# A change to a kernel

A Trainium2 kernel in Tile for eight cores. Each change is traced through the code before it is run; then its result is given, and at the end why.

## The inputs

From the reference program:

~~~python
D_MODEL = 2048
BATCH = 1
SEQ = 256
DEPTH = 2
N_MIXERS = 2
N_ATTN_LAYERS = (DEPTH + 1) // 2
N_REC_LAYERS = DEPTH // 2
N_HEADS = 16
HEAD_DIM = D_MODEL // N_HEADS
MOBA_BLOCK = 256
MOBA_TOPK = 3
Q_CHUNK = 32
NUM_BUCKETS = 32
MAX_DISTANCE = 4096
D_RNN = D_MODEL
N_GATE_BLOCKS = 16
GATE_BLOCK = D_RNN // N_GATE_BLOCKS
CONV_WIDTH = 4
LRU_C = 8.0
D_FF = 4 * D_MODEL
EPS = 1e-6
kernel_name = "moba_rglru_interleaved_trunk"
_drawn_inputs = setup_float32
def setup_float32(seed: int = 0) -> dict:
    key = jax.random.key(0)
    ks = jax.random.split(key, 20)
    f32 = jnp.float32
    nrm = lambda k, shape, s: jax.random.normal(k, shape, f32) * s
    u = jax.random.uniform(ks[13], (N_REC_LAYERS, D_RNN), f32, 0.9, 0.999)
    a0 = u ** (1.0 / LRU_C)
    lam = jnp.log(a0) - jnp.log1p(-a0)
    return {
        "x": nrm(ks[0], (BATCH, SEQ, D_MODEL), 1.0),
        "rel_bias": nrm(ks[1], (NUM_BUCKETS, N_HEADS), 0.5),
        "mix_norm": 1.0 + nrm(ks[2], (DEPTH, D_MODEL), 0.02),
        "mlp_norm": 1.0 + nrm(ks[3], (DEPTH, D_MODEL), 0.02),
        "final_norm": 1.0 + nrm(ks[4], (D_MODEL,), 0.02),
        "attn_w_qkv": nrm(ks[5], (N_ATTN_LAYERS, D_MODEL, 3 * N_HEADS * HEAD_DIM), D_MODEL ** -0.5),
        "attn_w_o": nrm(ks[6], (N_ATTN_LAYERS, N_HEADS * HEAD_DIM, D_MODEL), D_MODEL ** -0.5),
        "rec_w_in": nrm(ks[7], (N_REC_LAYERS, D_MODEL, 2 * D_RNN), D_MODEL ** -0.5),
        "rec_conv_w": nrm(ks[8], (N_REC_LAYERS, CONV_WIDTH, D_RNN), CONV_WIDTH ** -0.5),
        "rec_conv_b": nrm(ks[9], (N_REC_LAYERS, D_RNN), 0.01),
        "rec_w_rg": nrm(ks[10], (N_REC_LAYERS, N_GATE_BLOCKS, GATE_BLOCK, GATE_BLOCK), GATE_BLOCK ** -0.5),
        "rec_b_rg": nrm(ks[11], (N_REC_LAYERS, D_RNN), 0.01),
        "rec_w_ig": nrm(ks[12], (N_REC_LAYERS, N_GATE_BLOCKS, GATE_BLOCK, GATE_BLOCK), GATE_BLOCK ** -0.5),
        "rec_b_ig": nrm(ks[14], (N_REC_LAYERS, D_RNN), 0.01),
        "rec_lambda": lam,
        "rec_w_out": nrm(ks[15], (N_REC_LAYERS, D_RNN, D_MODEL), D_RNN ** -0.5),
        "mlp_w1": nrm(ks[16], (DEPTH, D_MODEL, D_FF), D_MODEL ** -0.5),
        "mlp_w2": nrm(ks[17], (DEPTH, D_FF, D_MODEL), D_FF ** -0.5),
    }
def setup_float32(seed=0):
    import zlib
    import numpy as np
    out = dict(_drawn_inputs(seed))
    spreads = {}
    factors = {'mix_norm': 3.576,
     'final_norm': 23.732,
     'rec_conv_b': 19.404,
     'rec_b_rg': 169.377,
     'rec_b_ig': 31.142,
     'mlp_norm': 5.136}
    for name, (base, spread) in spreads.items():
        noise = np.random.default_rng([zlib.crc32(name.encode()), seed]).standard_normal(out[name].shape)
        drawn = base * np.exp(spread * noise) if base else spread * noise
        out[name] = __import__('jax').numpy.asarray(drawn.astype(out[name].dtype))
    for name, factor in factors.items():
        out[name] = (out[name] * factor).astype(out[name].dtype)
    return out
def setup_inputs():
    return {k: jnp.asarray(v).astype(jnp.bfloat16) for k, v in setup_float32(0).items()}
~~~

## The kernel

This version passes the check below.

~~~python
import math
import ml_dtypes
import numpy as np
import concourse.bass as bass
import concourse.tile as tile
from concourse import mybir
BF = mybir.dt.bfloat16
F32 = mybir.dt.float32
ALU = mybir.AluOpType
ACTF = mybir.ActivationFunctionType
AX = mybir.AxisListType
ET = mybir.EngineType
G = [list(range(8))]
ALL8 = ("core_a", "core_b", "hbm")
EPS = 1e-6
D = 2048
T = 128
SCALE = 128.0 ** -0.5
BUCKET_START = [0, 1, 2, 3, 4, 5, 6, 7, 8, 9, 10, 11, 12, 13, 14, 15, 16, 23, 32, 46, 64, 91, 128, 182, 256]
def input_shard_spec():
    return {
        "rel_bias": (None, ALL8),
        "mlp_norm": (None, ALL8),
        "final_norm": (ALL8,),
        "attn_w_o": (None, None, ALL8),
        "rec_conv_w": (None, None, ALL8),
        "rec_conv_b": (None, ALL8),
        "rec_w_rg": (None, ALL8, None, None),
        "rec_b_rg": (None, ALL8),
        "rec_w_ig": (None, ALL8, None, None),
        "rec_b_ig": (None, ALL8),
        "rec_lambda": (None, ALL8),
        "rec_w_out": (None, None, ALL8),
        "mlp_w1": (None, None, ALL8),
    }
def bucket_rows():
    e = np.zeros((33, 384), np.float32)
    for i in range(384):
        dist = 255 - i
        if dist >= 0:
            b = max(j for j in range(24) if BUCKET_START[j] <= dist)
            e[b, i] = 1.0
        else:
            e[32, i] = -1e30
    return e.astype(ml_dtypes.bfloat16)
def kernel(tc, ins, outs):
    nc = tc.nc
    from contextlib import ExitStack
    with ExitStack() as es:
        cst = es.enter_context(tc.tile_pool(name="cst", bufs=1))
        wp = es.enter_context(tc.tile_pool(name="wp", bufs=1))
        ap = es.enter_context(tc.tile_pool(name="ap", bufs=1))
        rp = es.enter_context(tc.tile_pool(name="rp", bufs=1))
        pp = es.enter_context(tc.tile_pool(name="pp", bufs=4, space=bass.MemoryType.PSUM))
        dp = es.enter_context(tc.tile_pool(name="dp", bufs=1, space=bass.MemoryType.DRAM))
        es.enter_context(tc.manual_schedule(engines={ET.PE, ET.SP, ET.DVE, ET.Activation, ET.Pool}))
        body(nc, tc, ins, outs, cst, wp, ap, rp, pp, dp)
def body(nc, tc, ins, outs, cst, wp, ap, rp, pp, dp):
    V, S, PE, P = nc.vector, nc.scalar, nc.tensor, nc.gpsimd
    def bank(dt=F32, n=512, tag="b"):
        return pp.tile([128, n], dt, tag=tag, bufs=4, name="bank_" + tag)
    def bc(a, shape, axis):
        return a.unsqueeze(axis).to_broadcast(shape)
    issued = []
    def after(i, name):
        tc.add_manual_dep(
            i.ins, name, mybir.DependencyInfo(mybir.DependencyClass.Sync, mybir.DependencyReason.DATA), reason="order"
        )
    def wdma(out, in_, window=4):
        i = nc.sync.dma_start(out, in_)
        if len(issued) >= window:
            after(i, issued[-window].ins.name)
        issued.append(i)
        return i
    todo = []
    gate_ins = {}
    def pump(n, gate=None):
        for f in todo[:n]:
            i = f()
            if gate is not None:
                after(i, gate.ins.name)
                gate = None
        del todo[:n]
    def later(out, in_, window=4):
        todo.append(lambda: wdma(out, in_, window))
    x = ins["x"]
    idt = cst.tile([128, 256], BF, name="idt")
    identc = nc.inline_tensor(np.concatenate([np.eye(128), np.eye(128)[::-1]], 1).astype(ml_dtypes.bfloat16), name="idents")
    pid = nc.sync.partition_id()
    vec = cst.tile([16, 128], BF, name="vec")
    vecb = cst.tile([16, 128], BF, name="vecb")
    xin = [rp.tile([128, D], BF, tag="k8", bufs=4, name="xin%d" % c) for c in range(2)]
    for h in range(2):
        S.dma_start(xin[0][:, h * 1024:(h + 1) * 1024], x[0, 0:T, h * 1024:(h + 1) * 1024])
        if h == 0:
            S.dma_start(idt[:], identc[:, :])
            S.dma_start(vec[0:16, :], ins["mix_norm"][0, :].rearrange("(b c) -> b c", c=128))
    ones_b = cst.tile([128, 128], BF, name="ones_b")
    V.memset(ones_b[:], 1.0)
    def warm(n):
        ps = bank()
        for _ in range(n):
            PE.matmul(ps[:, 0:128], ones_b[:], ones_b[:], start=True, stop=True)
    P.dma_start(vecb[0:4, :], ins["mlp_norm"].rearrange("l (b c) -> (l b) c", c=128))
    P.dma_start(vecb[4:12, :], ins["rec_conv_w"].rearrange("o j (b c) -> (o j b) c", c=128))
    P.dma_start(vecb[12:14, :], ins["rec_conv_b"].rearrange("o (b c) -> (o b) c", c=128))
    P.dma_start(vecb[14:16, :], ins["rec_lambda"].rearrange("o (b c) -> (o b) c", c=128))
    rel = cst.tile([33, 2], BF, name="rel")
    V.memset(rel[:], 1.0)
    S.dma_start(rel[0:32, :], ins["rel_bias"][:, :])
    erow = cst.tile([33, 384], BF, name="erow")
    econst = nc.inline_tensor(bucket_rows(), name="bucket_rows")
    S.dma_start(erow[:], econst[:, :])
    ident, anti = idt[:, 0:128], idt[:, 128:256]
    identf = cst.tile([128, 128], F32, name="identf")
    V.tensor_copy(identf[:], ident)
    ones_f = cst.tile([128, 128], F32, name="ones_f")
    V.memset(ones_f[:], 1.0)
    mhalf = cst.tile([128, 1], F32, name="mhalf")
    V.memset(mhalf[:], -0.5)
    tiny = cst.tile([128, 1], F32, name="tiny")
    V.memset(tiny[:], 1e-30)
    epsc = cst.tile([128, 1], F32, name="epsc")
    V.memset(epsc[:], EPS)
    bpad = cst.tile([128, 512], BF, name="bpad")
    V.memset(bpad[:], 0.0)
    P.dma_start(bpad[0:1, 0:256], ins["rec_b_rg"][:, :])
    P.dma_start(bpad[0:1, 256:512], ins["rec_b_ig"][:, :])
    gfin = cst.tile([128, 256], BF, name="gfin")
    wqkv = []
    src = ins["attn_w_qkv"][0].rearrange("(kb p) (t c) -> kb p t c", p=128, t=3)
    for k in range(16):
        if k == 4:
            wdma(xin[1][:], x[0, T:2 * T, :], window=7)
        if k % 2 == 0:
            t2 = wp.tile([128, 2, 768], BF, tag="wA%d" % (k // 2), name="wqkv%d" % k)
        t = t2[:, k % 2, :].rearrange("p (t c) -> p t c", t=3)
        gate_ins["wqkv%d" % k] = wdma(t, src[k][:, :, bass.ds(pid * 256, 256)], window=7)
        wqkv.append(t)
    xs = ap.tile([128, 2, 256], BF, name="xs")
    wdma(xs[:], x[0].rearrange("(c p) d -> p c d", p=128)[:, :, bass.ds(pid * 256, 256)])
    vec2 = cst.tile([2, 128], BF, name="vec2")
    nc.sync.dma_start(vec2[:], ins["mix_norm"][1, bass.ds(pid * 256, 256)].rearrange("(b c) -> b c", c=128))
    def load_sq(name, key, window=4, parts=1):
        r = []
        s = ins[key][0].rearrange("(kb p) c -> p kb c", p=128)
        for k in range(4):
            t = wp.tile([128, 4, 256], BF, tag="sq%d" % k, name="%s%d" % (name, k))
            for q in range(parts):
                n = 4 // parts
                later(t[:, q * n:q * n + n, :], s[:, 4 * k + q * n:4 * k + q * n + n, :], window)
            r += [t[:, j, :] for j in range(4)]
        return r
    def load_w1(l, window=4, parts=1):
        r = {}
        sv = ins["mlp_w1"][l].rearrange("(kb p) c -> p kb c", p=128)
        n = 2 // parts
        for h in range(2):
            for k in range(8):
                t = wp.tile([128, 2, 512], BF, tag="w1_%d_%d" % (h, k), name="w1_%d_%d_%d" % (l, h, k))
                for q in range(parts):
                    later(t[:, q * n:q * n + n, :], sv[:, 2 * k + q * n:2 * k + q * n + n, h * 512:(h + 1) * 512],
                          window)
                r[h, 2 * k], r[h, 2 * k + 1] = t[:, 0, :], t[:, 1, :]
        return r
    def load_w2_rows():
        r = {}
        for h in range(2):
            for k in range(8):
                t = wp.tile([128, 1024], BF, tag="w2_%d_%d" % (h, k), name="w2r_%d_%d" % (h, k))
                for q in range(2):
                    later(t[:, q * 512:(q + 1) * 512], ins["mlp_w2"][
                        0, bass.ds(pid * 1024 + k * 128, 128), h * 1024 + q * 512:h * 1024 + (q + 1) * 512], 8)
                r[k, h] = t
        return r
    def load_w2_cols():
        r = {}
        sv = ins["mlp_w2"][1].rearrange("(r h j p) c -> h r p j c", r=8, h=2, j=4, p=128)
        for h in range(2):
            for k in range(8):
                t = wp.tile([128, 4, 256], BF, tag="w2_%d_%d" % (h, k), name="w2c_%d_%d" % (h, k))
                for q in range(2):
                    later(t[:, 2 * q:2 * q + 2, :], sv[h, k][:, 2 * q:2 * q + 2, bass.ds(pid * 256, 256)], 4 + h)
                for j in range(4):
                    r[h, k, j] = t[:, j, :]
        return r
    def load_win():
        r = []
        s = ins["rec_w_in"][0].rearrange("(kb two p) (t c) -> kb t p two c", p=128, t=2, two=2)
        for k in range(8):
            t = wp.tile([128, 2, 768], BF, tag="wA%d" % k, name="win%d" % k)
            tv = t[:, :, 0:512].rearrange("p two (t c) -> p two t c", t=2)
            for h in range(2):
                later(tv[:, :, h, :], s[k, h][:, :, bass.ds(pid * 256, 256)], 6)
            r += [tv[:, 0], tv[:, 1]]
        return r
    wo = load_sq("wo", "attn_w_o")
    w1 = [load_w1(0), None]
    w2r = load_w2_rows()
    win = load_win()
    later(gfin[:], ins["final_norm"][:].partition_broadcast(128), 5)
    wgate = wp.tile([128, 4, 128], BF, name="wgate")
    later(wgate[:, 0:2, :], ins["rec_w_rg"][0].rearrange("n c d -> c n d"), 3)
    later(wgate[:, 2:4, :], ins["rec_w_ig"][0].rearrange("n c d -> c n d"), 3)
    wout = load_sq("wout", "rec_w_out", 5, 2)
    w1[1] = load_w1(1, 4, 2)
    w2c = load_w2_cols()
    pump(8)
    vt = cst.tile([128, 36], F32, name="vt")
    gx0, gl0, gl1, gm1 = vt[:, 0:16], vt[:, 16:18], vt[:, 18:20], vt[:, 32:34]
    convb, lam = vt[:, 28:30], vt[:, 30:32]
    def vec_cols(lo, hi, src):
        vp = bank(BF, 1024)
        n = hi - lo
        PE.transpose(vp[:, 0:n], src, ident[0:n, 0:n])
        V.tensor_copy(vt[:, lo:hi], vp[:, 0:n])
    rtok, xT = [], []
    ssx = [cst.tile([128, 1], F32, name="ssx%d" % c) for c in range(2)]
    def x_in(c):
        xt = rp.tile([128, 16, T], BF, tag="recv%d" % c, bufs=2, name="xT%d" % c)
        for h in range(2):
            tp = bank(BF, 1024)
            for j in range(8):
                b = h * 8 + j
                PE.transpose(tp[:, j * 128:(j + 1) * 128], xin[c][:, b * 128:(b + 1) * 128], ident)
            if c == 0 and h == 0:
                vec_cols(0, 16, vec[0:16, :])
            V.tensor_tensor(
                xt[:, h * 8:h * 8 + 8, :],
                tp[:].rearrange("p (j t) -> p j t", t=T),
                bc(gx0[:, h * 8:h * 8 + 8], [128, 8, T], 2),
                op=ALU.mult,
            )
        xT.append(xt)
        sq = rp.tile([128, D], BF, tag="k8", bufs=4, name="sqx")
        S.activation(sq[:], xin[c][:], ACTF.Square, accum_out=ssx[c][:])
    def stats_x(c):
        rt = ap.tile([128, 1], F32, name="rtok%d" % c)
        V.tensor_scalar(rt[:], ssx[c][:], 1.0 / D, EPS, op0=ALU.mult, op1=ALU.add)
        P.tensor_tensor(rt[:], rt[:], mhalf[:], op=ALU.pow)
        rtok.append(rt)
    warm(24)
    x_in(0)
    warm(8)
    def bcast_row(col, name):
        dg = rp.tile([128, 128], F32, tag="dg", bufs=2, name="dg")
        V.tensor_scalar(dg[:], identf[:], col, None, op0=ALU.mult)
        ps = bank()
        PE.matmul(ps[:, 0:T], ones_f[:], dg[:], start=True, stop=True)
        return ps[:, 0:T]
    btoe = cst.tile([128, 2, 256], BF, name="btoe")
    def relpos():
        bp = bank()
        PE.matmul(bp[0:2, 0:384], rel[:], erow[:], start=True, stop=True)
        brow = cst.tile([2, 384], BF, name="brow")
        V.tensor_copy(brow[:], bp[0:2, 0:384])
        bdram = dp.tile([2, 384], BF, name="bdram")
        P.dma_start(bdram[:], brow[:])
        return bdram
    def relpos_load(bdram):
        bsrc = bdram[:]
        i = P.dma_start(btoe[:], bass.AP(bsrc.tensor, bsrc.offset, [[1, 128], [384, 2], [1, 256]]))
        after(i, gate_ins["wqkv13"].ins.name)
    def lam_consts():
        V.tensor_scalar(la[:], lam, -1.0, None, op0=ALU.mult)
        V.tensor_tensor(la[:], la[:], lam, op=ALU.max)
        S.activation(e[:], la[:], ACTF.Exp, scale=-1.0)
        V.tensor_scalar(w[:], e[:], 1.0, None, op0=ALU.add)
        V.tensor_scalar(dd[:], w[:], -1.0, None, op0=ALU.add)
        V.tensor_scalar(m[:], dd[:], 0.0, None, op0=ALU.is_equal)
        S.activation(ln[:], w[:], ACTF.Ln)
        S.activation(junk[:], tiny[:], ACTF.Tanh)
        V.tensor_tensor(ln[:], ln[:], m[:], op=ALU.add)
        V.tensor_tensor(dd[:], dd[:], m[:], op=ALU.add)
        V.reciprocal(dd[:], dd[:])
        V.tensor_tensor(ln[:], ln[:], dd[:], op=ALU.mult)
        V.tensor_tensor(e[:], e[:], ln[:], op=ALU.mult)
        V.tensor_scalar(c4[:], lam, 0.0, None, op0=ALU.min)
        V.tensor_tensor(c4[:], c4[:], e[:], op=ALU.subtract)
        V.tensor_scalar(c4[:], c4[:], 4.0, None, op0=ALU.mult)
    junk = cst.tile([128, 1], F32, name="junk")
    la, e, w, dd, m, ln, c4 = [cst.tile([128, 2], F32, name="lam%d" % i) for i in range(7)]
    rr = []
    def make_rr(c):
        ps = bcast_row(rtok[c][:], "r")
        r2 = rp.tile([128, 2, T], F32, tag="rg%d" % c, bufs=1, name="rr%d" % c)
        S.activation(r2[:, 0, :], ps, ACTF.Copy, scale=SCALE)
        S.activation(r2[:, 1, :], ps, ACTF.Copy)
        rr.append(r2)
    qkp, vps, qk, vv = [None, None], [None, None], [None, None], [None, None]
    def qkv_step(k, c):
        if k == 0:
            qkp[c], vps[c] = bank(tag="a"), bank(tag="a")
        for n in range(4):
            PE.matmul(
                qkp[c][:, n * 128:(n + 1) * 128],
                wqkv[k][:, n // 2, (n % 2) * 128:(n % 2 + 1) * 128],
                xT[c][:, k, :],
                start=(k == 0 and n == 0), stop=(k == 15), skip_group_check=True,
            )
        PE.matmul(vps[c][:, 0:256], xT[c][:, k, :], wqkv[k][:, 2, :], start=(k == 0), stop=(k == 15))
    def qkv_out(c):
        t = ap.tile([128, 2, 2, T], BF, name="qk%d" % c)
        V.tensor_tensor(
            t[:], qkp[c][:].rearrange("p (a h t) -> p a h t", a=2, h=2),
            bc(rr[c][:], [128, 2, 2, T], 2), op=ALU.mult,
        )
        qk[c] = t
        t = ap.tile([128, 256], BF, name="v%d" % c)
        S.activation(t[:], vps[c][:, 0:256], ACTF.Copy, scale=rtok[c][:])
        vv[c] = t
    xr = ap.tile([128, 2, 3 + 2 * T], BF, name="xr")
    cdiag = cst.tile([128, 8, 128], BF, name="cdiag")
    for k in range(16):
        qkv_step(k, 0)
        if k == 0:
            bdram = relpos()
        if k == 1:
            stats_x(0)
        if k == 3:
            x_in(1)
        if k == 5:
            vec_cols(16, 32, vecb[:])
            V.memset(xr[:, :, 0:3], 0.0)
            stats_x(1)
            relpos_load(bdram)
        if k == 8:
            make_rr(0)
        if k in (11, 13):
            qkv_step((k - 11) // 2, 1)
    qkv_out(0)
    class Group:
        n, block = 0, None
    def open_group(tiles, sems):
        close_group()
        outs_ = []
        for t in tiles:
            outs_ += [t[:, 0], t[:, 1]] if len(t.shape) == 4 else [t[:]]
        Group.block = tc.collective(replica_groups=G, shared_outs=outs_, sems=sems, stream="g%d" % Group.n)
        Group.cc = Group.block.__enter__()
        Group.left = list(Group.cc.sems)
        Group.n += 1
    def close_group():
        if Group.block is not None:
            assert not Group.left
            Group.block.__exit__(None, None, None)
            Group.block = None
    def exchange(dst, src, rearrange=None, repeat="R p f -> S p R f"):
        cc, sem = Group.cc, Group.left.pop(0)
        kw = dict(rearrange=rearrange) if rearrange else dict(repeat=repeat)
        inc = cc.remote_dma_broadcast_einops(dst, src, remote_sem=sem, **kw)
        cc.wait_inc(sem, inc, acquire=[dst])
    def recv_tile(c, name):
        return rp.tile([128, 2, 8, T], BF, tag="recv%d" % c, bufs=2, name=name)
    EVEN_ODD = list(range(0, 16, 2)) + list(range(1, 16, 2))
    def ss_tile(c):
        return rp.tile([128, 8, 1], F32, tag="ssall%d" % c, bufs=2, name="ssall")
    def scores(c):
        kw = T * (c + 1)
        sp = bank()
        spv = sp[:].rearrange("p (h k) -> p h k", h=2)
        for h in range(2):
            PE.matmul(spv[:, h, 0:kw], anti, btoe[:, h, 256 - kw:256], start=(h == 0), stop=False, skip_group_check=True)
            for kc in range(c + 1):
                PE.matmul(spv[:, h, kc * T:(kc + 1) * T], qk[c][:, 0, h, :], qk[kc][:, 1, h, :],
                          start=False, stop=True, skip_group_check=True)
        nmax = rp.tile([128, 2], F32, tag="nmax", bufs=2, name="nmax")
        V.tensor_reduce(nmax[:], spv[:, :, 0:kw], axis=AX.X, op=ALU.max, negate=True)
        pt = rp.tile([128, 2, 256], BF, tag="p", bufs=2, name="p")
        sm = rp.tile([128, 2], F32, tag="sm", bufs=2, name="sm")
        for h in range(2):
            S.activation(pt[:, h, 0:kw], spv[:, h, 0:kw], ACTF.Exp, bias=nmax[:, h:h + 1], accum_out=sm[:, h:h + 1])
        rs = rp.tile([128, 2], F32, tag="rs", bufs=2, name="rs")
        V.reciprocal(rs[:], sm[:])
        for h in range(2):
            V.tensor_scalar(pt[:, h, 0:kw], pt[:, h, 0:kw], rs[:, h:h + 1], None, op0=ALU.mult)
        return pt
    def p_transpose(c, pt):
        ptp = bank(BF, 1024)
        for h in range(2):
            for kc in range(c + 1):
                i = h * (c + 1) + kc
                PE.transpose(ptp[:, i * T:(i + 1) * T], pt[:, h, kc * T:(kc + 1) * T], ident)
        n = 2 * (c + 1) * T
        pT = rp.tile([128, 512], BF, tag="pT", bufs=1, name="pT")
        V.tensor_copy(pT[:, 0:n], ptp[:, 0:n])
        return pT
    def attend(c, pT, dst):
        for h in range(2):
            op = bank()
            for kc in range(c + 1):
                i = h * (c + 1) + kc
                PE.matmul(op[:, 0:T], vv[kc][:, h * 128:(h + 1) * 128], pT[:, i * T:(i + 1) * T],
                          start=(kc == 0), stop=(kc == c))
            o = rp.tile([128, T], BF, tag="o", bufs=4, name="o")
            gate_ins["o%d" % c] = S.copy(o[:], op[:, 0:T])
            exchange(dst[:, h], o[:])
    for k in range(2, 4):
        qkv_step(k, 1)
    pA = scores(0)
    for k in range(4, 9):
        qkv_step(k, 1)
    pA = p_transpose(0, pA)
    for k in range(9, 10):
        qkv_step(k, 1)
    oT = [recv_tile(c, "oT%d" % c) for c in range(2)]
    x1 = [recv_tile(0, "x1_0"), None]
    open_group([oT[0], x1[0], oT[1]], 6)
    attend(0, pA, oT[0])
    make_rr(1)
    for k in range(10, 16):
        qkv_step(k, 1)
    qkv_out(1)
    pump(3, gate_ins["o0"])
    res = []
    xsp = bank(BF, 1024)
    for c in range(2):
        for j in range(2):
            PE.transpose(xsp[:, (c * 2 + j) * T:(c * 2 + j + 1) * T], xs[:, c, j * 128:(j + 1) * 128], ident)
    for c in range(2):
        t = ap.tile([128, 2, T], F32, name="res%d" % c)
        V.tensor_copy(t[:].rearrange("p j t -> p (j t)"), xsp[:, c * 256:(c + 1) * 256])
        res.append(t)
    vec_cols(32, 34, vec2[:])
    def prep(c, g):
        rg = rp.tile([128, 2, T], F32, tag="rg%d" % c, bufs=1, name="rg")
        V.tensor_tensor(rg[:], res[c][:], bc(g, [128, 2, T], 2), op=ALU.mult)
        return rg
    def publish_half(c, src, g, rg, dst, j):
        mine = rp.tile([128, T], BF, tag="mine%d" % c, bufs=4, name="mine")
        i = V.scalar_tensor_tensor(mine[:], src, g[:, j:j + 1], rg[:, j, :], op0=ALU.mult, op1=ALU.add)
        exchange(dst[:, j], mine[:])
        return i
    def publish(c, srcs, g, rg, dst, name):
        for j in range(2):
            gate_ins[name] = publish_half(c, srcs[j], g, rg, dst, j)
    def settle(c, srcs):
        new = ap.tile([128, 2, T], F32, tag="resn%d" % c, bufs=2, name="resn")
        for j in range(2):
            V.tensor_tensor(new[:, j, :], srcs[j], res[c][:, j, :], op=ALU.add)
        sq = rp.tile([128, 256], BF, tag="sq%d" % c, bufs=2, name="sq")
        S.activation(sq[:], new[:].rearrange("p j t -> p (j t)"), ACTF.Square)
        res[c] = new
        return sq
    def publish_ss(c, sq, ssall):
        sp = bank()
        for j in range(2):
            PE.matmul(sp[:, 0:1], sq[:, j * T:(j + 1) * T], ones_b[:, 0:1], start=(j == 0), stop=(j == 1))
        ssm = rp.tile([128, 1], F32, tag="ssm%d" % c, bufs=2, name="ssm")
        V.tensor_copy(ssm[:], sp[:, 0:1])
        exchange(ssall[:], ssm[:])
    def stat(ssall, c, power):
        t = rp.tile([128, 1], F32, tag="st%d" % c, bufs=2, name="st")
        V.tensor_reduce(t[:], ssall[:].rearrange("p r f -> p (r f)"), axis=AX.X, op=ALU.add)
        V.tensor_scalar(t[:], t[:], 1.0 / D, EPS, op0=ALU.mult, op1=ALU.add)
        if power == -1.0:
            V.reciprocal(t[:], t[:])
        else:
            P.tensor_tensor(t[:], t[:], mhalf[:], op=ALU.pow)
        return t
    def diag(t):
        dg = rp.tile([128, 128], F32, tag="dg", bufs=2, name="dg")
        V.tensor_scalar(dg[:], identf[:], t[:], None, op0=ALU.mult)
        return dg
    def row(dg, c):
        ps = bank()
        PE.matmul(ps[:, 0:T], ones_f[:], dg[:], start=True, stop=True)
        o = rp.tile([128, T], F32, tag="srow%d" % c, bufs=2, name="srow")
        S.copy(o[:], ps[:, 0:T])
        return o
    def proj_cols(w, act, j):
        ps = bank(tag="a")
        for n, k in enumerate(EVEN_ODD):
            PE.matmul(ps[:, 0:T], w[k][:, j * 128:(j + 1) * 128], act[:, k % 2, k // 2, :],
                      start=(n == 0), stop=(n == 15))
        return ps[:, 0:T]
    def proj(w, act, between=None):
        ps = [bank(tag="a"), bank(tag="a")]
        for par in range(2):
            for j in range(2):
                for k in range(par, 16, 2):
                    PE.matmul(ps[j][:, 0:T], w[k][:, j * 128:(j + 1) * 128],
                              act[:, par, k // 2, :], start=(k == 0), stop=(k == 15))
            if par == 0 and between:
                between()
        return [p[:, 0:T] for p in ps]
    ss1, sq1 = [None, None], [None, None]
    pre = [prep(c, gl0) for c in range(2)]
    wps = []
    for j in range(2):
        wps.append(proj_cols(wo, oT[0], j))
        gate_ins["x1_0"] = publish_half(0, wps[j], gl0, pre[0], x1[0], j)
    sq1[0] = settle(0, wps)
    pB = scores(1)
    pump(5, gate_ins["x1_0"])
    pump(len(todo))
    def relu2(ps, dst, h):
        rl = rp.tile([128, 512], F32, tag="rl", bufs=1, name="rl")
        if h == 0:
            S.activation(rl[:], ps[:], ACTF.Relu)
            V.scalar_tensor_tensor(dst, ps[:], 0.0, rl[:], op0=ALU.max, op1=ALU.mult)
        else:
            V.tensor_scalar(rl[:], ps[:], 0.0, None, op0=ALU.max)
            S.activation(dst, rl[:], ACTF.Square)
    def w1_half(l, act, c, h, dst, hooks={}):
        ps = bank(tag="a")
        for n, k in enumerate(EVEN_ODD if h == 0 else range(16)):
            if n in hooks:
                hooks[n]()
            for f in range(4):
                PE.matmul(ps[:, f * T:(f + 1) * T], w1[l][h, k][:, f * 128:(f + 1) * 128],
                          act[:, k % 2, k // 2, :],
                          start=(n == 0 and f == 0), stop=(n == 15), skip_group_check=True)
        relu2(ps, dst, h)
    def w1_piece(c, h, hooks={}):
        piece = rp.tile([128, 512], BF, tag="hp", bufs=2, name="hp")
        w1_half(1, x3[c], c, h, piece[:], hooks)
        return piece
    def send_piece(c, h, piece):
        exchange(hg[c, h][:], piece[:])
    def w2_rows(hid, j, sh, hooks={}):
        ps = bank(tag="a")
        for k in range(8):
            if k in hooks:
                hooks[k]()
            for n in range(4):
                PE.matmul(ps[:, n * T:(n + 1) * T], w2r[k, sh][:, (2 * n + j) * 128:(2 * n + j + 1) * 128],
                          hid[:, k, :], start=(k == 0 and n == 0), stop=(k == 7), skip_group_check=True)
        return ps
    def spill(part, ps, j, sh, row):
        V.tensor_tensor(part[:, j, 4 * sh:4 * sh + 4, :], ps[:].rearrange("p (s t) -> p s t", t=T),
                        bc(row, [128, 4, T], 1), op=ALU.mult)
    def scatter(part, dst, j):
        exchange(dst[:, j], part[:, j], rearrange="R p S f -> S p R f")
    def fold(rcv, j):
        ps = bank()
        for r in range(8):
            PE.matmul(ps[:, 0:T], ident, rcv[:, j, r, :], start=(r == 0), stop=(r == 7))
        return ps[:, 0:T]
    class Rec:
        pass
    hid = [rp.tile([128, 8, T], BF, tag="hid", bufs=2, name="hid") for _ in range(2)]
    hv = [[hid[c][:, 4 * h:4 * h + 4, :].rearrange("p f t -> p (f t)") for h in range(2)] for c in range(2)]
    def late_o(k):
        if k == 0:
            pTB.append(p_transpose(1, pB))
        elif k == 1:
            attend(1, pTB[0], oT[1])
            pump(3, gate_ins["o1"])
            pump(len(todo))
        else:
            wps = proj(wo, oT[1])
            x1[1] = recv_tile(1, "x1_1")
            ss1[0], ss1[1] = ss_tile(0), ss_tile(1)
            open_group([x1[1], ss1[0], ss1[1]], 4)
            publish(1, wps, gl0, pre[1], x1[1], "x1_1")
            sq1[1] = settle(1, wps)
            publish_ss(0, sq1[0], ss1[0])
    pTB = []
    w1_half(0, x1[0], 0, 0, hv[0][0], {8: lambda: late_o(0), 11: lambda: late_o(1)})
    w1_half(0, x1[0], 0, 1, hv[0][1], {6: lambda: late_o(2)})
    lam_consts()
    for i in range(8):
        V.tensor_scalar(cdiag[:, i, :], ident, vt[:, 20 + i:21 + i], None, op0=ALU.mult)
    w1_half(0, x1[1], 1, 0, hv[1][0])
    publish_ss(1, sq1[1], ss1[1])
    st1 = [diag(stat(ss1[0], 0, -1.0)), None]
    w1_half(0, x1[1], 1, 1, hv[1][1])
    st1[1] = diag(stat(ss1[1], 1, -1.0))
    srow = [row(st1[0], 0), None]
    part = [rp.tile([128, 2, 8, T], BF, tag="k8", bufs=4, name="part") for _ in range(2)]
    rcv = [recv_tile(c, "p%d" % c) for c in range(2)]
    x2 = [recv_tile(c, "x2_%d" % c) for c in range(2)]
    ss2 = [ss_tile(c) for c in range(2)]
    open_group([rcv[0], x2[0], ss2[0]], 5)
    pre, fps = [None, None], [[None, None], [None, None]]
    for j in range(2):
        for sh in range(2):
            spill(part[0], w2_rows(hid[0], j, sh), j, sh, srow[0][:])
        scatter(part[0], rcv[0], j)
        if j == 0:
            srow[1] = row(st1[1], 1)
        pre[j] = prep(j, gm1)
    def rec_part(ps, c, half, par, js=(0, 1)):
        for j in js:
            for k in range(par, 16, 2):
                PE.matmul(ps[:, j * T:(j + 1) * T], win[k][:, half, j * 128:(j + 1) * 128],
                          x2[c][:, par, k // 2, :], start=(k == 0 and j == 0), stop=(k == 15),
                          skip_group_check=True)
    def v2(ps):
        return ps[:, 0:256].rearrange("p (j t) -> p j t", t=T)
    hst = [None, None]
    def rec_x(c, R):
        R.row = row(R.dg, c)
        V.tensor_tensor(xr[:, :, 3 + c * T:3 + (c + 1) * T], v2(R.psx), bc(R.row[:], [128, 2, T], 1), op=ALU.mult)
    def rec_conv(c, R):
        cps = bank()
        for j in range(2):
            for q in range(4):
                PE.matmul(cps[:, j * T:(j + 1) * T], cdiag[:, q * 2 + j, :], xr[:, j, c * T + q:c * T + q + T],
                          start=(q == 0), stop=(q == 3))
        R.xc = rp.tile([128, 2, T], F32, tag="xc", bufs=1, name="xc")
        R.xcb = rp.tile([128, 2, T], BF, tag="xcb", bufs=2, name="xcb")
        V.tensor_tensor(R.xcb[:], v2(cps), bc(convb, [128, 2, T], 2), op=ALU.add)
        for j in range(2):
            S.activation(R.xc[:, j, :], cps[:, j * T:(j + 1) * T], ACTF.Identity, bias=convb[:, j:j + 1])
    def t3(name, n=2):
        return rp.tile([128, n, T], F32, tag=name, bufs=1, name=name)
    def rec_gates(c, R):
        gps = [bank(), bank()]
        R.th = t3("th", 4)
        for w_, act in ((bpad, None), (wgate, R.xcb)):
            for g in range(4):
                o = gps[g // 2][:, (g % 2) * T:(g % 2 + 1) * T]
                if act is None:
                    PE.matmul(o, bpad[:, g * 128:(g + 1) * 128], ones_b[:], start=(g % 2 == 0), stop=False,
                              skip_group_check=True)
                else:
                    PE.matmul(o, wgate[:, g, :], R.xcb[:, g % 2, :], start=False, stop=True, skip_group_check=True)
        for g in range(2):
            S.activation(R.th[:, 2 * g:2 * g + 2, :].rearrange("p g t -> p (g t)"), gps[g][:, 0:256], ACTF.Tanh,
                         scale=0.5)
    def rec_decay(R):
        L, R.a, R.u, R.gi = t3("L"), t3("a"), t3("u"), t3("gi")
        V.scalar_tensor_tensor(L[:], R.th[:, 0:2, :], 1.0, bc(c4[:], [128, 2, T], 2), op0=ALU.add, op1=ALU.mult)
        R.tn = t3("tn")
        S.activation(R.a[:], L[:], ACTF.Exp)
        S.activation(R.tn[:], L[:], ACTF.Tanh, scale=-1.0)
        V.scalar_tensor_tensor(R.gi[:], R.th[:, 2:4, :], 1.0, R.xc[:], op0=ALU.add, op1=ALU.mult)
    def rec_root(R):
        u = R.u
        V.tensor_tensor(u[:], R.a[:], R.a[:], op=ALU.mult)
        V.scalar_tensor_tensor(u[:], u[:], 1.0, R.tn[:], op0=ALU.add, op1=ALU.mult)
        S.activation(u[:], u[:], ACTF.Sqrt, bias=tiny[:], scale=1.0)
    def rec_in(R):
        V.scalar_tensor_tensor(R.u[:], R.u[:], 0.5, R.gi[:], op0=ALU.mult, op1=ALU.mult)
    def gelu_a(R):
        R.gt, R.g2 = t3("gt"), t3("g2")
        V.tensor_tensor(R.gt[:], v2(R.psg), bc(R.row[:], [128, 2, T], 1), op=ALU.mult)
    def gelu_b(R):
        V.tensor_tensor(R.g2[:], R.gt[:], R.gt[:], op=ALU.mult)
    def gelu_c(R):
        V.scalar_tensor_tensor(R.g2[:], R.g2[:], 1.0 / 0.044715, R.gt[:], op0=ALU.add, op1=ALU.mult)
        S.activation(R.g2[:], R.g2[:], ACTF.Tanh, scale=0.044715 * math.sqrt(2.0 / math.pi))
    def gelu_d(R):
        V.scalar_tensor_tensor(R.gt[:], R.g2[:], 1.0, R.gt[:], op0=ALU.add, op1=ALU.mult)
    def rec_scan(c, R, j):
        if j == 0:
            hst[c] = ap.tile([128, 2, T], F32, tag="hh", bufs=2, name="hh")
        init = 0.0 if c == 0 else hst[0][:, j, T - 1:T]
        V.tensor_tensor_scan(hst[c][:, j, :], R.a[:, j, :], R.u[:, j, :], init, op0=ALU.mult, op1=ALU.add)
    def rec_y(c, R, dst, j):
        y = rp.tile([128, T], BF, tag="y", bufs=4, name="y")
        V.scalar_tensor_tensor(y[:], hst[c][:, j, :], 0.5, R.gt[:, j, :], op0=ALU.mult, op1=ALU.mult)
        exchange(dst[:, j], y[:])
    sq2, sq3 = [None, None], [None, None]
    R0, R1 = Rec(), Rec()
    def fold_publish(c, j):
        fps[c][j] = fold(rcv[c], j)
        publish_half(c, fps[c][j], gm1, pre[c], x2[c], j)
    def ss_x2(c):
        publish_ss(c, sq2[c], ss2[c])
    def w2b(j, sh, hooks={}):
        spill(part[1], w2_rows(hid[1], j, sh, hooks), j, sh, srow[1][:])
    fold_publish(0, 0)
    w2b(0, 0)
    fold_publish(0, 1)
    sq2[0] = settle(0, fps[0])
    w2b(0, 1, {7: lambda: ss_x2(0)})
    yT = [recv_tile(0, "y0"), None]
    open_group([rcv[1], x2[1], ss2[1], yT[0]], 7)
    scatter(part[1], rcv[1], 0)
    R0.psx = bank(tag="a")
    rec_part(R0.psx, 0, 0, 0)
    rec_part(R0.psx, 0, 0, 1)
    R0.dg = diag(stat(ss2[0], 0, -0.5))
    w2b(1, 0, {4: lambda: rec_x(0, R0), 7: lambda: rec_conv(0, R0)})
    fold_publish(1, 0)
    pre[0] = prep(0, gl1)
    rec_gates(0, R0)
    ps = w2_rows(hid[1], 1, 1)
    rec_decay(R0)
    rec_root(R0)
    spill(part[1], ps, 1, 1, srow[1][:])
    scatter(part[1], rcv[1], 1)
    S.activation(junk[:], tiny[:], ACTF.Tanh)
    R0.psg = bank(tag="a")
    rec_part(R0.psg, 0, 1, 0)
    rec_part(R0.psg, 0, 1, 1)
    rec_in(R0)
    rec_scan(0, R0, 0)
    rec_scan(0, R0, 1)
    gelu_a(R0)
    gelu_b(R0)
    R1.psx, R1.psg = bank(tag="a"), bank(tag="a")
    rec_part(R1.psx, 1, 0, 0, (0,))
    fold_publish(1, 1)
    sq2[1] = settle(1, fps[1])
    gelu_c(R0)
    rec_part(R1.psx, 1, 0, 0, (1,))
    rec_part(R1.psg, 1, 1, 0)
    ss_x2(1)
    gelu_d(R0)
    rec_y(0, R0, yT[0], 0)
    rec_y(0, R0, yT[0], 1)
    rec_part(R1.psx, 1, 0, 1)
    rec_part(R1.psg, 1, 1, 1)
    yT[1] = recv_tile(1, "y1")
    x3 = [recv_tile(c, "x3_%d" % c) for c in range(2)]
    pre[1] = prep(1, gl1)
    R1.dg = diag(stat(ss2[1], 1, -0.5))
    open_group([x3[0], yT[1], x3[1]], 6)
    wps = proj(wout, yT[0], lambda: rec_x(1, R1))
    publish(0, wps, gl1, pre[0], x3[0], "x3_0")
    rec_conv(1, R1)
    gelu_a(R1)
    gelu_b(R1)
    rec_gates(1, R1)
    gelu_c(R1)
    rec_decay(R1)
    rec_root(R1)
    sq3[0] = settle(0, wps)
    rec_in(R1)
    rec_scan(1, R1, 0)
    gelu_d(R1)
    rec_y(1, R1, yT[1], 0)
    rec_scan(1, R1, 1)
    rec_y(1, R1, yT[1], 1)
    def to_tok(c):
        t = rp.tile([128, 1], F32, tag="st%d" % c, bufs=2, name="st")
        V.tensor_reduce(t[:], ss3[c][:].rearrange("p r f -> p (r f)"), axis=AX.X, op=ALU.add)
        V.tensor_scalar(t[:], t[:], 1.0 / D, EPS, op0=ALU.mult, op1=ALU.add)
        inv = ap.tile([128, 1], F32, name="inv%d" % c)
        V.reciprocal(inv[:], t[:])
        ps = bank()
        for j in range(2):
            PE.transpose(ps[:, j * 128:(j + 1) * 128], res[c][:, j, :], identf[:])
        o = rp.tile([128, 256], F32, tag="wg%d" % c, bufs=1, name="rtk%d" % c)
        if c == 0:
            V.tensor_copy(o[:], ps[:, 0:256])
        else:
            V.tensor_scalar(o[:], ps[:, 0:256], t[:], None, op0=ALU.mult)
        return o, inv
    CUTS = ((slice(0, 256),), (slice(0, 160), slice(160, 256)))
    def fin_parts(c):
        f, at, r = fin[c][0][:].rearrange("p a r t -> p (a r t)"), 0, []
        for cs in CUTS[c]:
            n = cs.stop - cs.start
            r.append(f[:, at:at + 8 * n].rearrange("p (r d) -> p r d", r=8))
            at += 8 * n
        return r
    acc = [None, None]
    def w2_cols(c, h, qs=None):
        if h == 0:
            acc[c] = [bank(tag="a") for _ in CUTS[c]]
            for ps, cs in zip(acc[c], CUTS[c]):
                if c == 1:
                    PE.matmul(ps[:, 0:cs.stop - cs.start], identf[:], rtk[c][0][:, cs], start=True, stop=False)
        for r in range(8):
            for j in range(4):
                for q, cs in enumerate(CUTS[c]):
                    if qs is None or q in qs:
                        PE.matmul(acc[c][q][:, 0:cs.stop - cs.start], hg[c, h][:, r, j * T:(j + 1) * T],
                                  w2c[h, r, j][:, cs], start=(c == 0 and h == 0 and r == 0 and j == 0), stop=(h == 1 and r == 7 and j == 3))
    ssf = [cst.tile([128, len(CUTS[c])], F32, name="ssf%d" % c) for c in range(2)]
    def finish(c, q):
        inv, cs, ps = rtk[c][1], CUTS[c][q], acc[c][q]
        n = cs.stop - cs.start
        mine = rp.tile([128, n], BF, tag="minf%d" % q, bufs=2, name="minf")
        sq = rp.tile([128, 256], BF, tag="sq%d" % c, bufs=2, name="sq")
        scale = inv[:]
        if c == 0:
            V.scalar_tensor_tensor(rtk[0][0][:], ps[:, 0:n], inv[:], rtk[0][0][:], op0=ALU.mult, op1=ALU.add)
            ps, scale = rtk[0][0], 1.0
        S.activation(sq[:, 0:n], ps[:, 0:n], ACTF.Square, scale=scale, accum_out=ssf[c][:, q:q + 1])
        if q == len(CUTS[c]) - 1:
            exchange(fin[c][1][:], ssf[c][:])
        i = V.scalar_tensor_tensor(mine[:], ps[:, 0:n], scale, gfin[:, cs], op0=ALU.mult, op1=ALU.mult)
        exchange(fin_parts(c)[q], mine[:])
        return i
    def root(ssall, c):
        t = rp.tile([128, 1], F32, tag="st%d" % c, bufs=2, name="st")
        V.tensor_reduce(t[:], ssall[:].rearrange("p r f -> p (r f)"), axis=AX.X, op=ALU.add)
        S.activation(t[:], t[:], ACTF.Sqrt, scale=1.0 / D, bias=epsc[:])
        V.reciprocal(t[:], t[:])
        return t
    def normalize(c, r, first=None):
        y = rp.tile([128, 8, 256], BF, tag="k8", bufs=4, name="yo")
        n = 8 if c == 0 else 2
        for i, b in enumerate(range(0, 8, n)):
            V.tensor_scalar(y[:, b:b + n, CUTS[c][0]], fin_parts(c)[0][:, b:b + n, :], r[:], None, op0=ALU.mult)
            for cs, part in zip(CUTS[c][1:], fin_parts(c)[1:]):
                if i == 0:
                    V.tensor_scalar(y[:, b:b + n, cs], part[:, b:b + n, :], r[:], None, op0=ALU.mult)
                else:
                    S.activation(y[:, b:b + n, cs], part[:, b:b + n, :], ACTF.Copy, scale=r[:])
            if first:
                gate = first()
            i = (S if i == 3 else nc.sync).dma_start(
                outs[0][0, c * T:(c + 1) * T, b * 256:(b + n) * 256], y[:, b:b + n].rearrange("p r d -> p (r d)"))
            if first:
                after(i, gate.ins.name)
    def late_y():
        wps = proj(wout, yT[1])
        publish(1, wps, gl1, pre[1], x3[1], "x3_1")
        sq3[1] = settle(1, wps)
    def late_ss(c):
        publish_ss(c, sq3[c], ss3[c])
    ss3 = [ss_tile(c) for c in range(2)]
    hg = {(c, h): rp.tile([128, 8, 512], BF, tag="k8", bufs=4, name="hg%d%d" % (c, h))
          for c in range(2) for h in range(2)}
    pieces = [w1_piece(0, 0)]
    def after_y():
        late_y()
        open_group([hg[0, 0], ss3[0], hg[0, 1], ss3[1]], 4)
        send_piece(0, 0, pieces[0])
    pieces.append(w1_piece(0, 1, {9: after_y, 13: lambda: late_ss(0)}))
    send_piece(0, 1, pieces[1])
    late_ss(1)
    fin = [(recv_tile(c, "fin%d" % c), cst.tile([128, 8, len(CUTS[c])], F32, name="ssfa%d" % c)) for c in range(2)]
    open_group([hg[1, 0], hg[1, 1], *fin[0], *fin[1]], 7)
    send_piece(1, 0, w1_piece(1, 0))
    rtk = [to_tok(0), to_tok(1)]
    send_piece(1, 1, w1_piece(1, 1))
    w2_cols(0, 0)
    w2_cols(1, 0)
    w2_cols(0, 1)
    finish(0, 0)
    w2_cols(1, 1, (0,))
    r0 = root(fin[0][1], 0)
    finish(1, 0)
    w2_cols(1, 1, (1,))
    normalize(0, r0, lambda: finish(1, 1))
    normalize(1, root(fin[1][1], 1))
    close_group()
~~~

## The check

Each version is built for the chip and then run in the instruction-level simulator with its race detector on. The run must end, and the outputs must be finite and agree with the reference within bounds. A version can fail by a data race, a semaphore race, a deadlock, NaN or inf, wrong values, a read of memory that it has not written, or a refusal by the build. The simulator fills memory that was never written with NaN and refuses most reads of bytes that still belong to an earlier tile. Tile gives a tile its slot at its first write; tiles of one tag take their slots in the order in which the code first writes them, while other ready work may be reordered; a deadlock over slots is found when the kernel is built.

## Change 1, to the kernel above

~~~diff
--- before.py
+++ after.py
@@ -170,7 +170,8 @@
                 t = wp.tile([128, 1024], BF, tag="w2_%d_%d" % (h, k), name="w2r_%d_%d" % (h, k))
                 for q in range(2):
                     later(t[:, q * 512:(q + 1) * 512], ins["mlp_w2"][
-                        0, bass.ds(pid * 1024 + k * 128, 128), h * 1024 + q * 512:h * 1024 + (q + 1) * 512], 8)
+                        0, bass.ds(pid * 1024 + k * 128, 128), h * 1024 + q * 512:h * 1024 + (q + 1) * 512],
+                        5 if h == 0 and k < 5 else 8)
                 r[k, h] = t
         return r
     def load_w2_cols():
@@ -180,7 +181,7 @@
             for k in range(8):
                 t = wp.tile([128, 4, 256], BF, tag="w2_%d_%d" % (h, k), name="w2c_%d_%d" % (h, k))
                 for q in range(2):
-                    later(t[:, 2 * q:2 * q + 2, :], sv[h, k][:, 2 * q:2 * q + 2, bass.ds(pid * 256, 256)], 4 + h)
+                    later(t[:, 2 * q:2 * q + 2, :], sv[h, k][:, 2 * q:2 * q + 2, bass.ds(pid * 256, 256)], 5 + h)
                 for j in range(4):
                     r[h, k, j] = t[:, j, :]
         return r
@@ -260,7 +261,7 @@
     def relpos_load(bdram):
         bsrc = bdram[:]
         i = P.dma_start(btoe[:], bass.AP(bsrc.tensor, bsrc.offset, [[1, 128], [384, 2], [1, 256]]))
-        after(i, gate_ins["wqkv13"].ins.name)
+        after(i, gate_ins["wqkv11"].ins.name)
     def lam_consts():
         V.tensor_scalar(la[:], lam, -1.0, None, op0=ALU.mult)
         V.tensor_tensor(la[:], la[:], lam, op=ALU.max)
@@ -300,7 +301,7 @@
             )
         PE.matmul(vps[c][:, 0:256], xT[c][:, k, :], wqkv[k][:, 2, :], start=(k == 0), stop=(k == 15))
     def qkv_out(c):
-        t = ap.tile([128, 2, 2, T], BF, name="qk%d" % c)
+        t = ap.tile([128, 2, 2, T], F32, name="qk%d" % c)
         V.tensor_tensor(
             t[:], qkp[c][:].rearrange("p (a h t) -> p a h t", a=2, h=2),
             bc(rr[c][:], [128, 2, 2, T], 2), op=ALU.mult,
@@ -407,11 +408,11 @@
     x1 = [recv_tile(0, "x1_0"), None]
     open_group([oT[0], x1[0], oT[1]], 6)
     attend(0, pA, oT[0])
+    def prep(c, g):
+        rg = rp.tile([128, 2, T], F32, tag="rg%d" % c, bufs=1, name="rg")
+        V.tensor_tensor(rg[:], res[c][:], bc(g, [128, 2, T], 2), op=ALU.mult)
+        return rg
     make_rr(1)
-    for k in range(10, 16):
-        qkv_step(k, 1)
-    qkv_out(1)
-    pump(3, gate_ins["o0"])
     res = []
     xsp = bank(BF, 1024)
     for c in range(2):
@@ -422,10 +423,12 @@
         V.tensor_copy(t[:].rearrange("p j t -> p (j t)"), xsp[:, c * 256:(c + 1) * 256])
         res.append(t)
     vec_cols(32, 34, vec2[:])
-    def prep(c, g):
-        rg = rp.tile([128, 2, T], F32, tag="rg%d" % c, bufs=1, name="rg")
-        V.tensor_tensor(rg[:], res[c][:], bc(g, [128, 2, T], 2), op=ALU.mult)
-        return rg
+    pre = [prep(0, gl0), None]
+    for k in range(10, 16):
+        qkv_step(k, 1)
+    qkv_out(1)
+    pre[1] = prep(1, gl0)
+    pump(3, gate_ins["o0"])
     def publish_half(c, src, g, rg, dst, j):
         mine = rp.tile([128, T], BF, tag="mine%d" % c, bufs=4, name="mine")
         i = V.scalar_tensor_tensor(mine[:], src, g[:, j:j + 1], rg[:, j, :], op0=ALU.mult, op1=ALU.add)
@@ -485,7 +488,6 @@
                 between()
         return [p[:, 0:T] for p in ps]
     ss1, sq1 = [None, None], [None, None]
-    pre = [prep(c, gl0) for c in range(2)]
     wps = []
     for j in range(2):
         wps.append(proj_cols(wo, oT[0], j))
~~~

### Trace

1. Hunks, in order:
   - `load_w2_rows`: throttle window 5 for h=0, k<5, else 8. Tags `w2_h_k` are unchanged.
   - `load_w2_cols`: window `4 + h` becomes `5 + h`.
   - `relpos_load`: the gate moves from `wqkv13` to `wqkv11`; it covers the load of `btoe`.
   - `qk%d` becomes F32, pool `ap`. Its writer is `qkv_out` and its reader is `scores`.
   - `prep` is defined earlier. The `xsp` transposes, `res` and `vec_cols(32, 34)` move ahead of `qkv_step` 10..15. `pre[0]` is made before those steps, `pre[1]` after `qkv_out(1)`, and `pump(3, gate_ins["o0"])` comes last.
   - The old `pre = [prep(c, gl0) ...]` is removed.

2. Windows. Could a new window form a cycle or drop a needed wait? `after(i, issued[-window].ins.name)` always names an earlier DMA on the same SP list, so no edge points forward. For w2r, DMA n waits for n-5 during the first ten loads, then n-8. For w2c it waits for n-5 or n-6. Reuse of `w2_0_0` by `w2c_0_0` after `w2r_0_0` is protected by Tile's tracking of the slot's readers, not by the window. The number of `later` calls is unchanged, so `pump(8)`, `pump(3)` and `pump(5)` take the same entries.

3. `wqkv11`. The weight loop fills `gate_ins["wqkv%d" % k]` for k=0..15 before `relpos_load` runs at k=5, so the name exists. The read of `bdram` still follows its write through the DRAM tile dependency; the gate only delayed the load.

4. F32 `qk`, operand legality. The writer has PSUM F32 and SBUF F32 inputs and an SBUF F32 output, with one PSUM input, which VectorE allows. In `scores`, both operands of the second matmul are `qk` slices, [128,128] F32 each, so the dtypes agree. F32 matmul already runs in `row` with `ones_f` and `dg`. Could mixing it with the bf16 `anti`/`btoe` matmul break accumulation? The output is fp32 PSUM for both. `w2_cols(1, 0)` likewise starts with `identf` F32 and continues in bf16. The first matmul still carries `start=(h == 0)`, and the h=1 columns find clear bits and overwrite, as the Trainium skill's PSUM page describes for disjoint columns. Values only get more precise.

5. Space, in bytes per partition, with 32-byte padding.
   - wp: 24576 + 8192 + 32768 + 32768 + 1024 = 99328.
   - cst: 9472, including `cdiag` 2048, `bpad` 1024, `btoe` 1024, `brow` 768, `erow` 768 and 32-byte small tiles.
   - ap: xs 1024, rtok 64, qk 4096, v 1024, xr 1056, res 2048, resn 4096, hh 2048, inv 64 = 15520.
   - rp: k8 4×8192 = 32768, recv 16384, and the other tags 37824 = 86976.

   The sum is 211296. The Trainium skill's SBUF page gives about 208 KiB usable, 212992. It fits with about 1696 bytes left; the growth is 2048. The limit is stated as approximate, so a small risk remains.

6. Tag `rg%d`, bufs=1, is shared by `make_rr` and `prep`. Does `pre[0]` overwrite live `rr[0]`? Its last reader is the `bc(rr[0][:]...)` in `qkv_out(0)`, earlier on VectorE. Does `pre[1]` overwrite `rr[1]`? `qkv_out(1)` reads it and stands before `pre[1] = prep(1, gl0)`. Making both early would have needed the slot of a tile still to be read; the split avoids that.

7. Inputs of the early `prep(0)`: `res[0]` is appended just above. `gl0 = vt[:, 16:18]` was written by `vec_cols(16, 32, ...)` at k=5. `pre` stays bound until after `late_o(2)`, which uses `pre[1]`.

8. PSUM tags. `qkp[1]` and `vps[1]` stay open in tag `a` while the moved code uses tag `b`. The `b` order remains: sp, ptp, op, op, r, xsp, vp. So r takes sp's slot, xsp takes ptp's, vp takes the first op's. Their last readers (exp, the pT copy, `S.copy`) all precede and need none of qkv steps 10..15.

9. Could the earlier transposes stall PE for ever? They wait for `xs` and `vec2`, both SP DMAs issued before `pump(8)` and depending only on earlier loads. The gated `pump(3)` still follows `attend(0)` and needs only the ACT copy and earlier loads. No back edge to PE appears.

10. Weighing: every reordered read has its writer ahead of it, and no slot cycle appears. The riskiest new access is `pre[1]` into `rr[1]`'s slot, closed by its place after `qkv_out(1)`; the tightest quantity is SBUF space, which adds up below the limit. The forecast is a pass.

Verdict before the run: it passes the check (chance of passing: 87 in 100).

### Result

The version passed the check.

## Why change 1 passed

A near version deadlocked:

~~~text
concourse.bass_interp.DeadlockException: Deadlock detected!
Tile rg_586 (needed by I-587, InstTensorTensor from kernel.py::413) is waiting for a slot of tag 'rg1' of pool 'rp' (bufs=1); all of that tag's slots are held by rr1_569.
If the tiles on a line above must be live at the same time, raise bufs= for their tag or give some of them another tag.
Core 0, ins I-619, InstTensorTensor from kernel.py::305 deadlocked waiting for instruction I-587, InstTensorTensor from kernel.py::413 to start in instruction I-619
Core 0, ins I-643, InstTensorScalarPtr from kernel.py::433 deadlocked waiting for instruction I-619, InstTensorTensor from kernel.py::305 to start in instruction I-643
[cut]
~~~

From that version to this one:

~~~diff
--- before.py
+++ after.py
@@ -424,8 +424,9 @@
         res.append(t)
     vec_cols(32, 34, vec2[:])
-    pre = [prep(c, gl0) for c in range(2)]
+    pre = [prep(0, gl0), None]
     for k in range(10, 16):
         qkv_step(k, 1)
     qkv_out(1)
+    pre[1] = prep(1, gl0)
     pump(3, gate_ins["o0"])
     def publish_half(c, src, g, rg, dst, j):
~~~

The risky place is tag `rg1` of pool `rp`, which has one buffer. `make_rr(1)` puts `rr1` there, and `prep(1, gl0)` needs the same slot for its `rg`. The slot comes free only after the last reader of `rr[1]`, the `bc(rr[c][:], ...)` multiply in `qkv_out(1)`. That multiply and the one in `prep` are both VectorE instructions, and the kernel fixes the order with `manual_schedule`.

This version writes `pre[1] = prep(1, gl0)` after `qkv_out(1)`, so the reader precedes the slot's next user. `pre[0]` may go early, because `rr[0]` was last read in `qkv_out(0)`.

The near version made both with `pre = [prep(c, gl0) for c in range(2)]` ahead of `qkv_step` 10..15. Its message says that `rg_586`, needed by I-587, waits for a slot of `rg1` held by `rr1_569`, and that I-619 waits for I-587 to start. I-619 is an `InstTensorTensor` from line 305, which the hunk headers of the change place at the `V.tensor_tensor` of `qkv_out`; as it comes after I-587, it is the `qkv_out(1)` multiply: the reader that would free the slot stood behind the instruction waiting for it. The deciding rule, one slot handed over only after its last reader, comes from the code's `bufs=1` and the message. The kernel before the change was protected by making `pre` after `qkv_out(1)`.

On a chip. No chip run of this version is shown, and a pass in the simulator leaves that open.

The trace in hindsight. The forecast was right. Step 6 decided it: it named the shared `rg%d` tag, found the last readers of `rr[0]` and `rr[1]`, and saw why both could not be made early.

The sums of step 5 hold on a recount: the `rp` tags besides `k8` and `recv` add up to 37824 bytes, `rp` to 86976 and the total to 211296, so about 1,500 bytes remain below about 212,800. The growth of 2048 bytes is right too. The pass settles the open doubt about space, and that the build and simulator accept F32 `qk` operands added to the bank that the bf16 matmul opened.

To carry over. When a tile's first write is moved earlier under a manual schedule, check its pool tag: with `bufs=1`, every reader of the tag's previous tile that runs on the same engine must already stand ahead of it on that engine's queue, and a reader on another engine must not wait for that write or for work behind it.
